# A change to a kernel

A Trainium2 kernel in Tile. Each change is traced through the code before it is run; then its result is given, and at the end why.

## The inputs

From the reference program:

~~~python
D_MODEL = 1024
BATCH = 1
SEQ = 512
DEPTH = 1
N_MIXERS = 2
RMS_EPS = 1e-6
MLA_HEADS = 8
QK_NOPE_DIM = 128
QK_ROPE_DIM = 64
V_HEAD_DIM = 128
Q_LORA_RANK = 384
KV_LORA_RANK = 256
ROPE_THETA = 10000.0
Q_BLOCK = 128
MLA_WIDTH = MLA_HEADS * V_HEAD_DIM
MLA_QK_DIM = QK_NOPE_DIM + QK_ROPE_DIM
MLA_IN_WIDTH = Q_LORA_RANK + KV_LORA_RANK + QK_ROPE_DIM + MLA_WIDTH
HYENA_WIDTH = D_MODEL
HYENA_ORDER = 2
SHORT_CONV = 3
POS_EMB_DIM = 33
POS_BANDS = (POS_EMB_DIM - 1) // 2
FILTER_HIDDEN = 64
N_DIRS = 2
DECAY_TARGET = 1e-2
FAST_DECAY_PCT = 0.3
SLOW_DECAY_PCT = 1.5
MIN_DECAY = math.log(DECAY_TARGET) / SLOW_DECAY_PCT
MAX_DECAY = math.log(DECAY_TARGET) / FAST_DECAY_PCT
FILTER_OUT_GAIN = 0.05
HYENA_IN_WIDTH = (HYENA_ORDER + 1) * HYENA_WIDTH + HYENA_WIDTH
GLA_HEADS = 4
GLA_DK = D_MODEL // 2
GLA_DV = D_MODEL
GLA_GATE_RANK = 16
GLA_TAU = 16.0
GLA_CHUNK = 64
DSA_HEADS = 8
DSA_HEAD_DIM = 128
DSA_LATENT = 256
IDX_HEADS = 8
IDX_DIM = 64
DSA_TOPK = 256
def setup_inputs(seed=0):
    out = dict(first_inputs(seed))
    for name, value in second_inputs(seed + 1).items():
        if name != "x":
            out[name + "_2"] = value
    return out
def setup_inputs(seed=0):
    import zlib
    import numpy as np
    out = dict(_drawn_inputs(seed))
    spreads = {}
    factors = {'l0_norm': 8.0,
     'l0_q_norm': 8.0,
     'l0_kv_norm': 8.0,
     'final_norm': 10.643,
     'gla_w_gate_up_2': 3.104,
     'gla_b_gate_2': 8.0,
     'gla_norm_g_2': 19.182,
     'dsa_kv_norm_g_2': 4.52,
     'norm2_g_2': 8.96}
    for name, (base, spread) in spreads.items():
        noise = np.random.default_rng([zlib.crc32(name.encode()), seed]).standard_normal(out[name].shape)
        drawn = base * np.exp(spread * noise) if base else spread * noise
        out[name] = __import__('jax').numpy.asarray(drawn.astype(out[name].dtype))
    for name, factor in factors.items():
        out[name] = (out[name] * factor).astype(out[name].dtype)
    return out
~~~

## The kernel

This version passes the check below. Parts that the changes do not touch are left out, as marked.

~~~python
import math
from contextlib import ExitStack
import numpy as np
import concourse.bass as bass
import concourse.tile as tile
from concourse import mybir
F32 = mybir.dt.float32
F32R = mybir.dt.float32r
I32 = mybir.dt.int32
U32 = mybir.dt.uint32
AF = mybir.ActivationFunctionType
OP = mybir.AluOpType
AX = mybir.AxisListType
PSUM = bass.MemoryType.PSUM
S = 512
D = 1024
KD = D // 128
EPS = 1e-6
NEG = -3.0e38
MARK = -3.4e38
BIG = -1.0e30
TD = 384
NE = 16384
NA = 28
ACT_G, POOL_U = (), (3,)
POOL_A = True
LAG = 4
PAIRS = ((0, 1, 16), (1, 1, 8), (2, 1, 5), (3, 1, 4), (4, 1, 3), (5, 3, 2), (8, 8, 1))
VEC = {}
# ... lines 30 to 34 left out
NVEC = _n
class Build:
    def __init__(self, tc, ins, out, dbg=None, upto=9):
        self.tc, self.nc, self.i, self.out = tc, tc.nc, ins, out
        self.dbg = dbg or {}
        self.upto = upto
        self.late, self.after = [], []
    def t(self, pool, shape, tag, dt=F32, bufs=None, name=None):
        kw = {} if bufs is None else {"bufs": bufs}
        return pool.tile(list(shape), dt, name=name or tag, tag=tag, **kw)
    def bank(self, name="bank"):
        return self.ps.tile([128, 512], F32, name=name, tag="bank")
    def s2(self, dt=F32, shape=(128, 512), name="s2"):
        return self.ab.tile(list(shape), dt, name=name, tag="s2", bufs=8)
    def col(self, shape=(128, 1), dt=F32):
        return self.cp.tile(list(shape), dt, name="col", tag="col", bufs=24)
    def two_halves(self, name):
        t = [self.xp.tile([128, 2, 8, 256], F32R, name=f"{name}{n}", tag="X") for n in range(2)]
        return [t[0][:, 0], t[1][:, 0]], [t[0][:, 1], t[1][:, 1]]
    def vec(self, name, j):
        c = VEC[name] + j
        return self.vecs[:, c:c + 1]
    def split(self, hi, lo, src, pool=False):
        nc = self.nc
        nc.scalar.activation(hi, src, AF.Copy)
        e = nc.gpsimd if pool else nc.vector
        e.tensor_tensor(lo, src, hi.bitcast(F32), op=OP.subtract)
    def mm3(self, ps, wh, wl, ah, al, first, last):
        mm = self.nc.tensor.matmul
        mm(ps, wh, ah, start=first, stop=False)
        mm(ps, wh, al, start=False, stop=False)
        mm(ps, wl, ah, start=False, stop=last)
    def wraw(self, ap, shape):
        raw = self.ab.tile([128] + list(shape), F32, name="wr", tag="wr", bufs=2)
        self.nc.sync.dma_start(out=raw, in_=ap)
        return raw
    def wload(self, ap, shape, pool=False, raw=None):
        if raw is None:
            raw = self.wraw(ap, shape)
        hi = self.ab.tile([128] + list(shape), F32R, name="wh", tag="wh", bufs=3)
        lo = self.ab.tile([128] + list(shape), F32R, name="wl", tag="wl", bufs=3)
        self.split(hi, lo, raw, pool)
        return hi, lo
    def rsqrt(self, ps, scale, eps_col):
        nc = self.nc
        w = ps.shape[1]
        sd = self.s2(name="sd")[:, :w]
        nc.scalar.activation(sd, ps, AF.Sqrt, bias=eps_col, scale=scale)
        r = self.s2(name="rstd")[:, :w]
        nc.vector.reciprocal(r, sd)
        return r
    def square_sum(self, n):
        nc, acc, ps = self.nc, [], self.bank()
        def product(x, hs, start, stop):
            self.late.append(lambda: nc.tensor.matmul(ps[:, hs], self.ones, x, start=start, stop=stop))
        def add(j, sq, hs=slice(0, 512)):
            if n < 4:
# ... lines 92 to 101 left out
            elif j == 0:
                acc.append(sq)
            else:
                nc.gpsimd.tensor_tensor(acc[0][:, hs], acc[0][:, hs], sq, op=OP.add)
        return ps, add
    def run_late(self, k):
        if k in (2, 5):
            for _ in range((len(self.late) + 1) // 2 if k == 2 else len(self.late)):
                self.late.pop(0)()
    def proj_halves(self, W, hi, lo, evict):
# ... lines 112 to 114 left out
        for j, hss in steps:
# ... lines 116 to 125 left out
            evict(j, hs, ps[:, hs])
    def proj_units(self, W, c0, n, hi, lo, evict, kt=KD, pool=False, raw=None, halves=0):
        ws = [self.wload(W[c0 + j], [kt, 128], pool) for j in range(halves)]
        pss = [self.bank() for _ in ws]
        for hf in range(2):
            hs = slice(256 * hf, 256 * hf + 256)
            for j, ((wh, wl), ps) in enumerate(zip(ws, pss)):
                for k in range(kt):
                    self.mm3(ps[:, hs], wh[:, k], wl[:, k], hi[:, k, hs], lo[:, k, hs], k == 0, k == kt - 1)
                    if not hf:
                        self.run_late(k)
                if hf:
                    evict(j, ps)
                yield
        for j in range(halves, n):
            wh, wl = self.wload(W[c0 + j], [kt, 128], pool and not (raw is not None and j < 2), raw if j == 0 else None)
            ps = self.bank()
            for k in range(kt):
                self.mm3(ps, wh[:, k], wl[:, k], hi[:, k], lo[:, k], k == 0, k == kt - 1)
                self.run_late(k)
                if k == 3:
                    yield
            evict(j, ps)
            yield
    def proj(self, *a, **k):
        for _ in self.proj_units(*a, **k):
            pass
    def flush(self):
        late, self.late = self.late, []
        for f in late:
            f()
    def save(self, name, ap):
        if name in self.dbg:
            self.nc.sync.dma_start(out=self.dbg[name], in_=ap)
    def run(self):
        tc, nc = self.tc, self.nc
        with ExitStack() as es:
            es.enter_context(tc.manual_schedule(engines={mybir.EngineType.PE}))
            pool = lambda name, **k: es.enter_context(tc.tile_pool(name=name, reuse_waits="tile", **k))
# ... lines 165 to 169 left out
            with tc.tile_pool(name="pa", bufs=1, reuse_waits="tile") as self.pa:
# ... lines 171 to 173 left out
            with tc.tile_pool(name="pb", bufs=1, reuse_waits="tile") as self.pb:
# ... lines 175 to 177 left out
            with tc.tile_pool(name="pc", bufs=1, reuse_waits="tile") as self.pc:
                self.phase_c(x3)
    def big(self, dt=F32, name="X"):
        return self.xp.tile([128, 8, 512], dt, name=name, tag="X")
    def consts(self):
        nc, i = self.nc, self.i
        c = self.cp
        self.vecs = c.tile([128, NVEC], F32, name="vecs")
        nc.sync.dma_start(out=self.vecs, in_=i["vecs"])
        self.ones = c.tile([128, 128], F32, name="ones")
        nc.vector.memset(self.ones, 1.0)
        self.eps = c.tile([128, 1], F32, name="eps")
        nc.vector.memset(self.eps, EPS)
        self.eps2 = c.tile([128, 1], F32, name="eps2")
        nc.vector.memset(self.eps2, EPS * EPS)
        self.one = c.tile([128, 1], F32, name="one")
        nc.vector.memset(self.one, 1.0)
    def late_consts(self):
        nc, i = self.nc, self.i
        self.ada_start()
        self.cos = self.pa.tile([128, 512], F32, name="cos", tag="cos", bufs=1)
        self.sin = self.pa.tile([128, 512], F32, name="sin", tag="sin", bufs=1)
        nc.sync.dma_start(out=self.cos, in_=i["cos"])
        nc.sync.dma_start(out=self.sin, in_=i["sin"])
        self.ident = self.cp.tile([128, 128], F32, name="ident")
        nc.sync.dma_start(out=self.ident, in_=i["ident"])
    def ada_start(self):
        nc, i = self.nc, self.i
        crep = self.pa.tile([128, 1024], F32, name="crep", tag="wa", bufs=2)
        nc.sync.dma_start(out=crep, in_=bass.AP(tensor=i["c"].tensor, offset=i["c"].offset,
                                                ap=[[0, 128], [1, 1024]]))
        self.sc = self.pa.tile([128, 1024], F32, name="sc", tag="sc", bufs=1)
        nc.scalar.activation(self.sc, crep, AF.Silu)
        self.ada = [self.cp.tile([128, n], F32, name=f"ada{n}") for n in (16, 32)]
        self.ada_raw = [self.cp.tile([128, n], F32, name=f"ada_raw{n}") for n in (16, 32)]
    def ada_cols(self, j0, j1):
        nc, i = self.nc, self.i
        with self.tc.high_priority(offset=-600):
            for j in range(j0, j1):
                w = self.pa.tile([128, 1024], F32, name="wada", tag="wa", bufs=2)
                nc.sync.dma_start(out=w, in_=i["w_adaT"][j * 128:(j + 1) * 128, :])
                junk = self.pa.tile([128, 1024], mybir.dt.bfloat16, name="junk", tag="junk", bufs=1)
                nc.vector.scalar_tensor_tensor(junk, w, 1.0, self.sc, op0=OP.mult, op1=OP.mult,
                                               accum_out=self.adac(j, self.ada_raw))
    def adac(self, j, t=None, n=1):
        t = t or self.ada
        return t[0][:, j:j + n] if j < 16 else t[1][:, j - 16:j - 16 + n]
    def ada_end(self, part):
        nc = self.nc
# ... lines 227 to 231 left out
        if part:
            n2 = self.vecs[:, VEC["norm2"]:VEC["norm2"] + 8]
            self.a2 = self.cp.tile([128, 8], F32, name="a2")
            nc.vector.scalar_tensor_tensor(self.a2, self.adac(32, n=8), 1.0, n2, op0=OP.add, op1=OP.mult)
            return
        self.a1 = self.cp.tile([128, 8], F32, name="a1")
# ... lines 238 to 241 left out
    def phase_a(self):
# ... lines 243 to 250 left out
        for k in range(KD):
            g = self.vec("l0_norm", k)
            nc.scalar.activation(xh[:, k], xT[:, k], AF.Copy, scale=g)
            nc.vector.scalar_tensor_tensor(xl[:, k], xT[:, k], g, xh[:, k].bitcast(F32),
                                           op0=OP.mult, op1=OP.subtract)
        with self.tc.high_priority(offset=-100):
# ... lines 257 to 264 left out
        sums, held = {}, []
        def ev_c(j, ps):
            nonlocal r0
            if j == 0 and r0 is None:
                def first():
                    nonlocal r0
                    for f in late0:
                        f()
                    r0 = self.rsqrt(s0, 1.0 / D, self.eps)
                    self.late_consts()
                    ev_c(0, ps)
                self.late += [lambda: None, first]
                return
            nc.vector.tensor_tensor(raw[:, j], ps, r0, op=OP.mult)
            if j < 5:
                sq = self.s2(name="sq")
                nc.scalar.activation(sq, raw[:, j], AF.Square)
                if j in (0, 3):
                    sums[j // 3] = self.square_sum(3 if j == 0 else 2)
                held.append(sq)
                if j in (2, 4):
# ... lines 286 to 288 left out
            self.ada_cols(j, j + 1)
        self.proj(i["w_a"], 0, 6, xh, xl, ev_c, pool=POOL_A, raw=w0)
        def ev_g(j, ps):
            z = self.s2(name="z")
            nc.vector.tensor_tensor(z, ps, r0, op=OP.mult)
            nc.scalar.activation(sg[:, j], z, AF.Silu)
            self.ada_cols(6 + 2 * j, 8 + 2 * j)
# ... lines 296 to 298 left out
        c2 = self.pa.tile([128, 2, 512], F32R, name="c2", tag="c2")
        ch = [cc[:, j] for j in range(5)]
        cl = [cc[:, 5 + j] for j in range(3)] + [c2[:, 0], c2[:, 1]]
        for j in range(5):
            g, r = (self.vec("q_norm", j), rq) if j < 3 else (self.vec("kv_norm", j - 3), rk)
            nc.vector.scalar_tensor_tensor(raw[:, j], raw[:, j], g, r, op0=OP.mult, op1=OP.mult)
            self.split(ch[j], cl[j], raw[:, j])
        kph = self.pa.tile([128, 512], F32R, name="kph", tag="kph", bufs=1)
        kpl = self.pa.tile([128, 512], F32R, name="kpl", tag="kpl", bufs=1)
        self.rope(raw[:, 5], kph, kpl)
        sg = self.big(name="sg")
        self.proj(i["w_a"], 6, 8, xh, xl, ev_g, pool=POOL_A)
        o = self.two_halves("o")
        st = {}
        def project(pair):
            wrh, wrl = self.wload(i["w_ur"][pair], [3, 128], True)
            kvh, kvl = self.wload(i["w_ukv"][pair], [2, 512], True)
            pr = self.bank()
            for k in range(3):
                self.mm3(pr, wrh[:, k], wrl[:, k], ch[k], cl[k], k == 0, k == 2)
            t1, t2 = self.s2(name="t1"), self.s2(name="t2")
            for b in range(4):
                nc.scalar.activation(t2[32 * b:32 * b + 32], pr[32 * (b ^ 1):32 * (b ^ 1) + 32], AF.Copy)
            nc.vector.tensor_tensor(t1, pr, self.cos, op=OP.mult)
            nc.vector.tensor_tensor(t2, t2, self.sin, op=OP.mult)
            nc.vector.tensor_tensor(t1, t1, t2, op=OP.add)
            qst = []
            for a in range(2):
                q = self.qk("qst")
                h_ = slice(64 * a, 64 * a + 64)
                l_ = slice(64 - 64 * a, 128 - 64 * a)
                nc.scalar.activation(q[h_], t1[h_], AF.Copy)
                nc.vector.tensor_tensor(q[l_], t1[h_], q[h_].bitcast(F32), op=OP.subtract)
                qst.append(q)
            yield
            vh = self.pa.tile([128, 4, 256], F32R, name="vh", tag="v", bufs=4)
            vl = self.pa.tile([128, 4, 256], F32R, name="vl", tag="v", bufs=4)
            for sj in range(4):
                ps = self.bank()
                sl = slice(128 * sj, 128 * sj + 128)
                for k in range(2):
                    self.mm3(ps[:, :256], ch[3 + k][:, sl], cl[3 + k][:, sl], kvh[:, k, 256:], kvl[:, k, 256:],
                             k == 0, k == 1)
                self.split(vh[:, sj], vl[:, sj], ps[:, :256])
                yield
            wqh, wql = self.wload(i["w_uq"][pair], [3, 256], True)
            for a in range(2):
                cs = slice(128 * a, 128 * a + 128)
                pk = self.bank()
                for k in range(2):
                    self.mm3(pk, kvh[:, k, cs], kvl[:, k, cs], ch[3 + k], cl[3 + k], k == 0, k == 1)
                kh, kl = self.qk("kh"), self.qk("kl")
                self.split(kh, kl, pk)
                yield
                pq = self.bank()
                for k in range(3):
                    self.mm3(pq, wqh[:, k, cs], wql[:, k, cs], ch[k], cl[k], k == 0, k == 2)
                qh, ql = self.qk("qh"), self.qk("ql")
                self.split(qh, ql, pq)
                st[pair, a] = [qh, ql, kh, kl, vh[:, :, cs], vl[:, :, cs], qst[a]]
                yield
        def attend():
            turns, sums = [], []
            for hd in range(8):
                qh, ql, kh, kl, vh, vl, qst = st[hd // 2, hd % 2]
                po = self.bank()
                for half in range(2):
                    ph = self.pa.tile([128, 4, 256], F32R, name="ph", tag="pT", bufs=4)
                    pl = self.pa.tile([128, 4, 256], F32R, name="pl", tag="pT", bufs=4)
                    for u in range(2):
                        ts_ = slice(256 * half + 128 * u, 256 * half + 128 * u + 128)
                        sc = self.bank()
                        self.mm3(sc, qh[:, ts_], ql[:, ts_], kh, kl, True, False)
                        nc.tensor.matmul(sc, qst[:, ts_], kph, start=False, stop=False)
                        nc.tensor.matmul(sc, qst[:, ts_], kpl, start=False, stop=True)
                        p = self.probs(sc, 512, 192 ** -0.5)
                        yield
                        if sums and sums[0][0] <= 4 * hd + 2 * half + u:
                            sums.pop(0)[1]()
                        turns.append(lambda p=p, ph=ph, pl=pl, u=u: self.turn(p, 512, ph, pl, u))
                        if len(turns) > 2:
                            turns.pop(0)()
                    sums.append((4 * hd + 2 * half + 4, lambda po=po, ph=ph, pl=pl, half=half, hd=hd, vh=vh, vl=vl:
                                 weigh(po, ph, pl, half, hd, vh, vl)))
            yield
            for f in turns[:1]:
                f()
            sums.pop(0)[1]()
            yield
            turns[1]()
            yield
            sums.pop(0)[1]()
        def weigh(po, ph, pl, half, hd, vh, vl):
            hs = slice(256 * half, 256 * half + 256)
            for sj in range(4):
                self.mm3(po[:, hs], vh[:, sj], vl[:, sj], ph[:, sj], pl[:, sj], sj == 0, sj == 3)
            og = self.s2(name="og")[:, :256]
            nc.vector.tensor_tensor(og, po[:, hs], sg[:, hd, hs], op=OP.mult)
            self.split(o[0][half][:, hd], o[1][half][:, hd], og)
        def fill():
            for pair in range(1, 4):
                yield from project(pair)
        for _ in project(0):
            pass
        fl = fill()
        for n, _ in enumerate(attend()):
            for _ in range(2 if n % 4 < 2 else 1):
                next(fl, None)
            if n % 3 == 0 and n < 30:
                self.ada_cols(22 + n // 3, 23 + n // 3)
# ... lines 409 to 411 left out
        fe = self.cp.tile([128, 8], F32, name="fe")
# ... lines 413 to 415 left out
        def ev_o(j, hs, ps):
            n = hs.stop - hs.start
            xr = self.ab.tile([128, n], F32, name="xr", tag="xr", bufs=1)
# ... lines 419 to 427 left out
            if j == 7:
                self.late.append(lambda: norm(hs))
            add1(j, qa, hs)
            if hs.start == 0:
                self.ada_cols(32 + 2 * j, 34 + 2 * j)
        def norm(hs):
            if hs.start == 0:
                self.ada_end(0)
                self.hh, self.hl = self.big(F32R, "hh"), self.big(F32R, "hl")
            self.modulate(x1, self.a1, 0, self.rsqrt(s2[:, hs], 1.0 / D, self.eps2), hs)
        def store(hs):
            rs1 = self.rsqrt(s1[:, hs], 1.0 / D, self.eps)
            for k in range(KD):
                t = self.s2(name="x2")[:, :256]
                nc.vector.scalar_tensor_tensor(t, x1[:, k, hs], self.vec("final_norm", k), rs1,
                                               op0=OP.mult, op1=OP.mult)
                nc.scalar.dma_start(out=self.x2d[:, k, hs], in_=t)
                if "x2" in self.dbg:
                    nc.scalar.dma_start(out=self.dbg["x2"][:, k, hs], in_=t)
        self.proj_halves(i["w_o"], *o, ev_o)
        self.ada_end(1)
        for hf in range(2):
            self.after.append(lambda hf=hf: store(slice(256 * hf, 256 * hf + 256)))
    def warm(self, ap):
        self.nc.scalar.activation(self.col(), ap, AF.Sqrt, scale=0.0)
    def modulate(self, x, a, s, r, hs):
        nc = self.nc
        def part(k0):
            for k in range(k0, min(k0 + 3, KD)):
                tmp = self.s2(name="tmp")[:, :256]
                nc.vector.scalar_tensor_tensor(tmp, x[:, k, hs], a[:, k:k + 1], r, op0=OP.mult, op1=OP.mult)
                sh = self.adac(s + k)
                nc.scalar.activation(self.hh[:, k, hs], tmp, AF.Identity, bias=sh)
                nc.vector.scalar_tensor_tensor(self.hl[:, k, hs], tmp, sh, self.hh[:, k, hs].bitcast(F32),
                                               op0=OP.add, op1=OP.subtract)
            if k0 + 3 < KD:
                self.late.append(lambda: part(k0 + 3))
        part(0)
    def rope(self, src, kph, kpl):
        nc = self.nc
        a, b = self.s2(name="ra"), self.s2(name="rb")
        nc.vector.tensor_tensor(a[:64], src[:64], self.cos[:64], op=OP.mult)
        nc.vector.tensor_tensor(b[:64], src[64:], self.sin[64:], op=OP.mult)
        nc.vector.tensor_tensor(a[:64], a[:64], b[:64], op=OP.add)
        for s in (slice(0, 64), slice(64, 128)):
            nc.scalar.activation(kph[s], a[:64], AF.Copy)
        nc.vector.tensor_tensor(kpl[:64], a[:64], kph[:64].bitcast(F32), op=OP.subtract)
        nc.scalar.activation(kpl[64:], kpl[:64].bitcast(F32), AF.Copy)
    def qk(self, name):
        return self.pa.tile([128, 512], F32R, name=name, tag="qk", bufs=16)
# ... lines 478 to 490 left out
    def turn(self, p, w, ph, pl, u):
        tr = self.bank()
        n = w // 128
        for sj in range(n):
            self.nc.tensor.transpose(tr[:, 128 * sj:128 * sj + 128], p[:, 128 * sj:128 * sj + 128], self.ident)
        us = slice(128 * u, 128 * u + 128)
        self.split(ph[:, :n, us], pl[:, :n, us], tr.rearrange("p (s t) -> p s t", t=128)[:, :n])
    def phase_b(self):
        nc, i, tc = self.nc, self.i, self.tc
        hh, hl = self.hh, self.hl
        W = i["w_b"]
        pb = self.pb
        Y = lambda name, dt=F32: pb.tile([128, 8, 512], dt, name=name, tag="Y", bufs=2)
        ckv = pb.tile([128, 4, 512], F32R, name="ckv")
        ch, cl = [ckv[:, 0], ckv[:, 1]], [ckv[:, 2], ckv[:, 3]]
        sel = [pb.tile([128, 256], F32, name="sel0")] + [
            pb.tile([128, 128 * (t + 1)], F32, name=f"sel{t}") for t in range(1, 4)]
        dist = pb.tile([128, 896], F32, name="dist")
# ... lines 509 to 513 left out
        with tc.tile_pool(name="pg", bufs=1, reuse_waits="tile") as pg:
            g2 = lambda name, dt=F32: pg.tile([128, 512], dt, name=name, tag="g2", bufs=15)
            sp = g2("sp")
            iwT = pg.tile([128, 4, 8], F32, name="iwT")
# ... lines 518 to 520 left out
            m64 = pg.tile([128, 128], U32, name="m64")
            nc.sync.dma_start(out=m64, in_=i["m64"])
            la = []
            at = [pg.tile([128, 512], F32, name=f"at{n}") for n in range(1)]
# ... lines 525 to 528 left out
            def index_scores(st, h):
                for tt in (1, 2, 3):
# ... lines 531 to 538 left out
                    if h == 0:
                        nc.vector.tensor_scalar(sel[tt], r[:, :w], wcol, None, op0=OP.mult)
                    else:
                        nc.vector.scalar_tensor_tensor(sel[tt], r[:, :w], wcol, sel[tt], op0=OP.mult, op1=OP.add)
            def iw_turn():
                tr = self.bank()
                for tt in range(4):
                    nc.tensor.transpose(tr[:, 64 * tt:64 * tt + 64], sp[:64, 128 * tt:128 * tt + 128],
                                        self.ident[:64, :64])
                nc.scalar.activation(iwT, tr[:, :256].rearrange("p (t c) -> p t c", c=64)[:, :, 32:40], AF.Copy,
                                     scale=8.0 ** -0.5)
            def ev_i(j, ps):
                if j == 0:
                    nc.scalar.activation(sp, ps, AF.Copy)
                    self.late.append(iw_turn)
                elif j == 1:
                    self.split(ikh, ikl, ps)
                elif j < 4:
                    nc.scalar.activation(raw[j - 2], ps, AF.Copy)
                    sq = self.s2(name="sq")
                    nc.scalar.activation(sq, ps, AF.Square)
                    self.late.append(lambda: nc.tensor.matmul(sums, self.ones, sq, start=(j == 2), stop=(j == 3)))
                else:
                    for a in range(2):
                        st = g2("st", F32R)
                        h_ = slice(64 * a, 64 * a + 64)
                        l_ = slice(64 - 64 * a, 128 - 64 * a)
                        nc.scalar.activation(st[h_], ps[h_], AF.Copy)
                        nc.vector.tensor_tensor(st[l_], ps[h_], st[h_].bitcast(F32), op=OP.subtract)
                        f = lambda st=st, a=a: index_scores(st, 2 * (j - 4) + a)
                        self.late.append(lambda f=f: self.late.append(f))
            self.proj(W, 0, 8, hh, hl, ev_i, pool=True, halves=3)
            rs = []
            for n in (64, 128):
                f = self.s2(name="rsf")
                nc.sync.dma_start(out=f, in_=i[f"rs{n}"])
                rs.append(pg.tile([128, 512], mybir.dt.bfloat16, name=f"rs{n}"))
# ... lines 576 to 590 left out
            def ev_qk(j, ps):
                t = g2("gqk")
                nc.scalar.activation(t, ps, AF.Copy, scale=(128 ** -0.5 if j % 2 == 0 else 1.0))
                qk[j] = t
            def gqk(h):
                def ev(j, ps):
                    ev_qk(2 * h + j, ps)
                yield from self.proj_units(W, 8 + 2 * h, 2, hh, hl, ev)
            for _ in gqk(0):
                pass
            rk = self.rsqrt(sums, 1.0 / 256, self.eps)
            for j in range(2):
# ... lines 603 to 606 left out
            for h in range(4):
                bs = [self.bank() for _ in range(4)]
                for kk in range(2):
                    wh, wl = self.wload(i["w_gv"][h, kk], [4, 256])
                    for tt in range(4):
                        ts_ = slice(128 * tt, 128 * tt + 128)
                        for k in range(4):
                            self.mm3(bs[tt][:, :256], hh[:, 4 * kk + k, ts_], hl[:, 4 * kk + k, ts_], wh[:, k], wl[:, k],
                                     kk == 0 and k == 0, kk == 1 and k == 3)
                for tt in range(4):
                    nc.scalar.activation(gv[:, tt, 256 * h:256 * h + 256], bs[tt][:, :256], AF.Copy)
                if h == 0:
                    self.flush()
            silu = {}
            def ev_r(j, ps):
                t = self.s2(name="silu")
                nc.scalar.activation(t, ps, AF.Silu)
                silu[j] = t
            def fill():
                for h in range(4):
                    if h < 3:
                        yield from gqk(h + 1)
                    def ev(j, ps, h=h):
                        ev_r(2 * h + j, ps)
                    yield from self.proj_units(W, 16 + 2 * h, 2, hh, hl, ev)
            c4 = lambda t: t.rearrange("p (b c) -> p b c", c=128)
            c8 = lambda t: t.rearrange("p (b c) -> p b c", c=64)
            ready = {}
            def decays(h):
                q, k = qk[2 * h], qk[2 * h + 1]
                T = 1.0 / 16
# ... lines 638 to 645 left out
                dec = pg.tile([128, 4], F32, name="dec", tag="dec", bufs=2)
                for t, src, sc, by, e in ((qd, b6, T, q, nc.vector), (ki, b6, -T, k, nc.vector),
# ... lines 648 to 650 left out
                    if t is q2:
                        nc.scalar.activation(dec, c4(q2)[:, :, 127], AF.Copy)
                    e.tensor_tensor(t, t, by, op=OP.mult)
                ready[h] = qd, ki, ke, q2, k2, dec
            def gla(h):
# ... lines 656 to 660 left out
                kt = g2("kt")
                nc.scalar.activation(kt[:, :384], p3[:, :384], AF.Copy)
                for n in range(4):
                    ns = slice(128 * n, 128 * n + 128)
# ... lines 665 to 669 left out
                nc.vector.copy_predicated(c4(a), m64[:, None, :].to_broadcast([128, 4, 128]), c4(p1))
                nc.scalar.activation(c4(a)[:64, :, 64:], c4(p2)[:64, :, 64:], AF.Copy)
                yield
                kv = [self.bank(), self.bank()]
                hs = slice(256 * h, 256 * h + 256)
# ... lines 675 to 677 left out
                S_ = [pg.tile([128, 256], F32, name="S_", tag="S_", bufs=3) for _ in range(3)]
                nc.scalar.activation(S_[0], kv[0][:, :256], AF.Copy)
                for n in (1, 2):
                    nc.vector.scalar_tensor_tensor(S_[n], S_[n - 1], dec[:, n:n + 1],
                                                   kv[n // 2][:, 256 * (n % 2):256 * (n % 2) + 256],
                                                   op0=OP.mult, op1=OP.add)
                yield
                yield
                po = [self.bank(), self.bank()]
                for vt in range(2):
# ... lines 688 to 691 left out
                        if n:
                            nc.tensor.matmul(po[vt][:, ns], S_[n - 1][:, 128 * vt:128 * vt + 128], q2[:, ns],
                                             start=False, stop=True)
                sq = [self.s2(name="sq") for _ in range(2)]
                for vt in range(2):
                    nc.scalar.activation(sq[vt], po[vt], AF.Square)
                yield
                ss = self.bank()
                for vt in range(2):
                    nc.tensor.matmul(ss, self.ones, sq[vt], start=(vt == 0), stop=(vt == 1))
                r = self.rsqrt(ss, 1.0 / 256, self.eps)
                for vt in range(2):
                    j = 2 * h + vt
                    o = self.s2(name="o")
                    nc.vector.scalar_tensor_tensor(o, po[vt], self.vec("gla_norm", j), r, op0=OP.mult, op1=OP.mult)
                    if j not in silu:
                        next(fl)
                    nc.vector.tensor_tensor(o, o, silu[j], op=OP.mult)
                    self.split(ogh[:, j], ogl[:, j], o)
                yield
            fl = fill()
            decays(0)
            while 3 not in qk:
                next(fl)
            for h in range(4):
                for n, _ in enumerate(gla(h)):
                    if n == 0 and h < 3:
                        while 2 * h + 3 not in qk:
                            next(fl)
                        decays(h + 1)
                    next(fl, None)
                    if n % 2:
                        next(fl, None)
            for _ in fl:
                pass
        for tt in (1, 2, 3):
            w = 128 * (tt + 1)
            s = sel[tt]
            cm = self.ab.tile([128, 128], F32, name="cm", tag="xr", bufs=1)
            nc.sync.dma_start(out=cm, in_=i["cm"])
            nc.vector.tensor_tensor(s[:, w - 128:], s[:, w - 128:], cm, op=OP.add)
            for _ in range(16):
                m8 = self.cp.tile([128, 8], F32, name="m8", tag="m8", bufs=4)
                nc.vector.max(m8, s)
                nc.vector.match_replace(s, m8, s, MARK)
            nc.vector.tensor_scalar(s, s, -3.2e38, BIG, op0=OP.is_gt, op1=OP.mult)
            self.save(f"sel{tt}", s)
        sgb = self.big(name="sgb")
        t1 = Y("t1")
        def ev_b(j, ps):
            nc.scalar.activation(sgb[:, j], ps, AF.Sigmoid)
        self.proj(W, 32, 8, hh, hl, ev_b)
        for j in range(8):
            sg = self.s2(name="sga")
            def ev_z(_, ps):
                nc.scalar.activation(sg, ps, AF.Sigmoid)
            def ev_a(_, ps):
                nc.vector.tensor_tensor(t1[:, j], ps, sg, op=OP.mult)
            self.proj(W, 24 + j, 1, hh, hl, ev_z)
            self.proj(i["w_ba"], j, 1, ogh, ogl, ev_a)
        self.save("t1", t1)
        odh, odl = self.big(F32R, "odh"), Y("odl", F32R)
        with tc.tile_pool(name="pd", bufs=1, reuse_waits="tile") as pd:
            st = {}
            qkt = lambda name: pd.tile([128, 512], F32R, name=name, tag="qk", bufs=7)
            def project(pair):
                wh, wl = self.wload(i["w_uk"][pair], [2, 512], True)
                vh = pd.tile([128, 4, 256], F32R, name="vh", tag="v", bufs=4)
                vl = pd.tile([128, 4, 256], F32R, name="vl", tag="v", bufs=4)
                for sj in range(4):
                    ps = self.bank()
                    sl = slice(128 * sj, 128 * sj + 128)
                    for k in range(2):
                        self.mm3(ps[:, :256], ch[k][:, sl], cl[k][:, sl], wh[:, k, 256:], wl[:, k, 256:], k == 0, k == 1)
                    self.split(vh[:, sj], vl[:, sj], ps[:, :256])
                    yield
                for a in range(2):
                    cs = slice(128 * a, 128 * a + 128)
                    pk = self.bank()
                    for k in range(2):
                        self.mm3(pk, wh[:, k, cs], wl[:, k, cs], ch[k], cl[k], k == 0, k == 1)
                    kh, kl = qkt("kh"), qkt("kl")
                    self.split(kh, kl, pk)
                    st[pair, a] = [kh, kl, vh[:, :, cs], vl[:, :, cs]]
                    yield
                    def ev_q(_, ps):
                        qh, ql = qkt("qh"), qkt("ql")
                        self.split(qh, ql, ps)
                        st[pair, a] += [qh, ql]
                    yield from self.proj_units(W, 40 + 2 * pair + a, 1, hh, hl, ev_q)
            def attend():
                turns, sums = [], []
                for hd in range(8):
                    while len(st.get((hd // 2, hd % 2), ())) < 6:
                        next(fl)
                    kh, kl, vh, vl, qh, ql = st[hd // 2, hd % 2]
                    po = self.bank()
                    for half in range(2):
                        ns = 2 * half + 2
                        ph = pd.tile([128, ns, 256], F32R, name="ph", tag=f"pT{half}", bufs=2)
                        pl = pd.tile([128, ns, 256], F32R, name="pl", tag=f"pT{half}", bufs=2)
                        if half:
                            for t in (ph, pl):
                                nc.gpsimd.memset(t[:, 3, :128].bitcast(F32), 0.0)
                        for u in range(2):
                            tt = 2 * half + u
                            w = max(256, 128 * (tt + 1))
                            ts_ = slice(128 * tt, 128 * tt + 128)
                            sc = self.bank()
                            self.mm3(sc[:, :w], qh[:, ts_], ql[:, ts_], kh[:, :w], kl[:, :w], True, True)
                            bias = self.s2(name="bias")
                            nc.gpsimd.tensor_scalar(bias[:, :w], dist[:, 384 - 128 * tt:384 - 128 * tt + w],
                                                    -(2.0 ** -(hd + 1)), 1.0, op0=OP.mult, op1=OP.mult)
                            nc.gpsimd.tensor_tensor(bias[:, :w], bias[:, :w], sel[tt][:, :w], op=OP.add)
                            nc.vector.scalar_tensor_tensor(bias[:, :w], sc[:, :w], 128 ** -0.5, bias[:, :w],
                                                           op0=OP.mult, op1=OP.add)
                            p = self.probs(bias, w, 1.0)
                            yield
                            if sums and sums[0][0] <= 4 * hd + tt:
                                sums.pop(0)[1]()
                            turns.append(lambda p=p, w=w, ph=ph, pl=pl, u=u: self.turn(p, w, ph, pl, u))
                            if len(turns) > 2:
                                turns.pop(0)()
                        sums.append((4 * hd + 2 * half + 4, lambda po=po, ph=ph, pl=pl, half=half, hd=hd, vh=vh, vl=vl:
                                     weigh(po, ph, pl, half, hd, vh, vl)))
                yield
                turns[0]()
                sums.pop(0)[1]()
                yield
                turns[1]()
                yield
                sums.pop(0)[1]()
            def weigh(po, ph, pl, half, hd, vh, vl):
                hs = slice(256 * half, 256 * half + 256)
                n = 2 * half + 2
                for sj in range(n):
                    self.mm3(po[:, hs], vh[:, sj], vl[:, sj], ph[:, sj], pl[:, sj], sj == 0, sj == n - 1)
                if half:
                    self.split(odh[:, hd], odl[:, hd], po)
            def fill():
                for pair in range(4):
                    yield from project(pair)
            fl = fill()
            for n, _ in enumerate(attend()):
                next(fl, None)
                if n % 2:
                    next(fl, None)
        yy = self.two_halves("y")
        def ev_y(j, ps):
            y = self.s2(name="y")
            nc.vector.tensor_tensor(y, ps, sgb[:, j], op=OP.mult)
            nc.vector.tensor_tensor(y, y, t1[:, j], op=OP.add)
            for hf in range(2):
                self.split(yy[0][hf][:, j], yy[1][hf][:, j], y[:, 256 * hf:256 * hf + 256])
        self.proj(i["w_bb"], 0, 8, odh, odl, ev_y)
        x3 = self.big(name="x3")
        ss, add = self.square_sum(8)
        def ev_3(j, hs, ps):
            n = hs.stop - hs.start
            xr = self.ab.tile([128, n], F32, name="xr", tag="xr", bufs=1)
            nc.sync.dma_start(out=xr, in_=self.x2d[:, j, hs])
            x = x3[:, j, hs]
            nc.vector.scalar_tensor_tensor(x, ps, self.adac(16 + j), xr, op0=OP.mult, op1=OP.add)
            sq = self.s2(name="sq")[:, :n]
            nc.scalar.activation(sq, x, AF.Square)
            add(j, sq, hs)
            if j == 3:
                self.warm(x[:, :1])
            if j == 7:
                self.late.append(lambda: norm(hs))
        def norm(hs):
            if hs.start == 0:
                self.hh, self.hl = self.big(F32R, "h2h"), self.big(F32R, "h2l")
            self.modulate(x3, self.a2, 24, self.rsqrt(ss[:, hs], 1.0 / D, self.eps), hs)
        self.proj_halves(i["w_out"], *yy, ev_3)
        self.save("x3", x3)
        return x3
    def phase_c(self, x3):
        nc, i, tc, pc = self.nc, self.i, self.tc, self.pc
        hh, hl = self.hh, self.hl
        NT = TD // 128
        gd = tc.dram_tile([TD // 32, 128, 128, 32], F32, name="gates_d")
        x3d = tc.dram_tile([4, 128, 1024], F32, name="x3_d")
        sub = pc.tile([128, 2, 128], F32, name="sub")
        nc.sync.dma_start(out=sub, in_=i["subT"])
        iota = pc.tile([128, 128], F32, name="iota")
        nc.sync.dma_start(out=iota, in_=i["iota"])
        idr = pc.tile([128, 128], F32R, name="idr")
        nc.scalar.activation(idr, self.ident, AF.Copy)
        vals = pc.tile([128, 4, 2, 8, 16], F32, name="vals")
        idxs = pc.tile([128, 4, 2, 8, 16], U32, name="idxs")
        coef = pc.tile([128, 128], F32, name="coef")
        sidx = pc.tile([128, 2, 128], I32, name="sidx")
        at = {}
        def a_units(j):
            wh, wl = au.pop(j, None) or self.wload(i["u"][j], [8, 128], True)
            ps = self.bank()
            for k in range(8):
                self.mm3(ps[:, :TD], wh[:, k], wl[:, k], hh[:, k, :TD], hl[:, k, :TD], k == 0, k == 7)
                if k == 2 and early:
                    au[j + 1] = self.wload(i["u"][j + 1], [8, 128], True)
                yield
            a = pc.tile([128, TD], F32, name="a", tag="a", bufs=NA + 1)
            nc.scalar.activation(a, ps[:, :TD], AF.Gelu)
            at[j] = a
        with tc.tile_pool(name="p1", bufs=1, reuse_waits="tile") as p1:
            def key_scores(q, h, side, S_):
                ps = self.bank()
                for tt in range(4):
                    nc.tensor.matmul(ps[:, 128 * tt:128 * tt + 128], q[:, 128 * tt:128 * tt + 128], sub[:, side],
                                     start=True, stop=True)
                nc.scalar.activation(S_[:, :, side], ps.rearrange("p (t n) -> p t n", n=128), AF.Copy)
                for tt in range(4):
                    self.top16(S_[:, tt, side], vals[:, tt, side, h], idxs[:, tt, side, h])
            S_ = {}
            def ev_q(j, ps):
                h = j // 2
                if j % 2 == 0:
                    S_[h] = p1.tile([128, 4, 2, 128], F32, name="S_", tag="S_", bufs=3)
                q = self.s2(name="q")
                nc.scalar.activation(q, ps, AF.Copy)
                self.late.append(lambda: key_scores(q, h, j % 2, S_[h]))
            self.proj(i["w_q"], 0, 16, hh, hl, ev_q, pool=True, halves=3)
            x3t = [None] * 4
            for tt in range(4):
                t = p1.tile([128, 1024], F32, name="x3t", tag="S_", bufs=3)
                for hf in range(2):
                    ps = self.bank()
                    for k in range(4):
                        nc.tensor.transpose(ps[:, 128 * k:128 * k + 128], x3[:, 4 * hf + k, 128 * tt:128 * tt + 128],
                                            self.ident)
                    nc.scalar.activation(t[:, 512 * hf:512 * hf + 512], ps, AF.Copy)
                nc.scalar.dma_start(out=x3d[tt], in_=t)
            self.flush()
        early, au = True, {0: self.wload(i["u"][0], [8, 128], True)}
        def ahead():
            for j in range(NE // 128):
                yield from a_units(j)
        al = ahead()
        self.pulled = 0
        def pull(n):
            for _ in range(n):
                next(al, None)
                self.pulled += 1
        with tc.tile_pool(name="p2", bufs=1, reuse_waits="tile") as p2:
# ... lines 937 to 940 left out
            for tt in range(NT):
# ... lines 942 to 944 left out
                T = p2.tile([128, 4, 128], F32, name="T", tag="T", bufs=3)
                nc.scalar.activation(T[:, :3], ps[:, :384].rearrange("p (n t) -> p n t", t=128), AF.Copy)
                nc.scalar.activation(T[:, 3], ps[:, :128], AF.Copy, scale=-1.0)
                Ts.append(T)
            def one_hots(g):
                T, t0 = Ts[g // 32], 4 * (g % 32)
                o1 = p2.tile([128, 4, 128], F32, name="o1", tag="o1", bufs=3)
                o2 = p2.tile([128, 4, 128], F32, name="o2", tag="o2", bufs=3)
                if g % 4 in ACT_G:
                    for u in range(4):
                        nc.scalar.activation(o1[:, u], iota, AF.Abs, bias=T[:, 3, t0 + u:t0 + u + 1])
                    nc.scalar.activation(o1, o1, AF.Relu, bias=self.one, scale=-1.0)
                else:
                    nc.vector.tensor_tensor(o1, iota[:, None, :].to_broadcast([128, 4, 128]),
                                            T[:, 0, t0:t0 + 4].unsqueeze(2).to_broadcast([128, 4, 128]),
                                            op=OP.is_equal)
                for u in range(4):
                    e = nc.gpsimd if u in POOL_U else nc.vector
                    e.tensor_scalar(o2[:, u], iota, T[:, 1, t0 + u:t0 + u + 1], T[:, 2, t0 + u:t0 + u + 1],
                                    op0=OP.is_equal, op1=OP.mult)
                return o1, o2
            oh = {0: one_hots(0)}
            for c in range(TD // 32):
                gb = self.xp.tile([128, 128, 32], F32, name="gb", tag="X")
                for g in range(8 * c, 8 * c + 8):
# ... lines 970 to 977 left out
                    nc.scalar.activation(gb[:, :, gs:gs + 4].rearrange("p j t -> p t j"),
                                         ps.rearrange("p (t j) -> p t j", j=128), AF.Copy)
                nc.scalar.dma_start(out=gd[c], in_=gb)
            ia, ib, gt = self.choose(3, 1, vals, idxs)
# ... lines 982 to 985 left out
        spx = self.xp.tile([128, 4, 1024], F32, name="spx", tag="X")
        h2t, ysp, rep, fg = [spx[:, n] for n in range(4)]
        rows = self.xp.tile([128, 4, 1024], F32, name="rows", tag="X")
        for hf in range(2):
            ps = self.bank()
            for k in range(4):
                for n, part in enumerate((hh, hl)):
                    nc.tensor.matmul(ps[:, 128 * k:128 * k + 128], part[:, 4 * hf + k, TD:], idr,
                                     start=(n == 0), stop=(n == 1))
            nc.scalar.activation(h2t[:, 512 * hf:512 * hf + 512], ps, AF.Copy)
        with tc.tile_pool(name="p3", bufs=1, reuse_waits="tile") as p3:
            Y = [self.bank() for _ in range(2 * NT)]
            G = {}
            asp = p3.tile([128, 128], F32, name="asp")
            def gather(e):
                table = i["u_rows"] if e < 128 else i["v"].rearrange("j p d -> (j p) d")
                r = rows[:, e % 4]
                ix = sidx[:, e // 128, e % 128:e % 128 + 1]
                nc.gpsimd.indirect_dma_start(out=r, out_offset=None, in_=table,
                                             in_offset=bass.IndirectOffsetOnAxis(ap=ix, axis=0))
                return e, r
            def sparse(e, r):
                if e < 128:
                    junk = p3.tile([128, 1024], mybir.dt.bfloat16, name="junk", tag="junk", bufs=1)
# ... lines 1010 to 1016 left out
                if e == 0:
                    nc.vector.tensor_scalar(ysp, r, coef[:, 0:1], None, op0=OP.mult)
                else:
                    nc.vector.scalar_tensor_tensor(ysp, r, coef[:, e:e + 1], ysp, op0=OP.mult, op1=OP.add)
            ws = {}
            def weights(j, pool=False):
                if j % 4 == 0:
                    G[j // 4] = p3.tile([128, TD // 32, 128], F32, name="G", tag="G", bufs=2)
                    nc.sync.dma_start(out=G[j // 4], in_=gd[:, :, j:j + 4].rearrange("c p j t -> p c (j t)"))
                w = p3.tile([128, TD], F32, name="w", tag="w", bufs=2)
                c = lambda t: t.rearrange("p (c t) -> p c t", t=32)
                nc.vector.tensor_tensor(c(w), c(at.pop(j)), G[j // 4][:, :, 32 * (j % 4):32 * (j % 4) + 32],
                                        op=OP.mult)
                wh = p3.tile([128, TD], F32R, name="wwh", tag="wwh", bufs=2)
                wl = p3.tile([128, TD], F32R, name="wwl", tag="wwl", bufs=2)
# ... lines 1032 to 1034 left out
            def finish(tt):
                t, xt = rows[:, tt], xts[:, tt]
                if tt == 3:
                    nc.vector.tensor_tensor(t, ysp, rep, op=OP.mult)
                else:
                    for n in range(2):
                        ns = slice(512 * n, 512 * n + 512)
# ... lines 1042 to 1050 left out
            NJ = NE // 128
# ... lines 1052 to 1055 left out
            for j in range(NJ):
# ... lines 1057 to 1063 left out
                for tt in range(NT):
                    ts_ = slice(128 * tt, 128 * tt + 128)
                    for jj in ((j,) if j < NJ - 2 else (j - 1, j)):
                        wh, wl, vh, vl = ws[jj]
                        for n in range(2):
# ... lines 1069 to 1080 left out
                if j == last:
                    xts = self.xp.tile([128, 4, 1024], F32, name="xts", tag="X")
# ... lines 1083 to 1087 left out
                if j == last + 2:
                    assert es == 256 and not got
                    for hf in range(2):
                        ps = self.bank()
                        for k in range(4):
                            dg = p3.tile([128, 128], F32, name="dg", tag="dg", bufs=2)
                            c = 40 + 4 * hf + k
                            nc.vector.tensor_scalar(dg, self.ident, self.adac(c), None, op0=OP.mult)
                            nc.tensor.matmul(ps[:, 128 * k:128 * k + 128], self.ones, dg, start=True, stop=True)
                        nc.scalar.activation(rep[:, 512 * hf:512 * hf + 512], ps, AF.Copy)
                if j == last + 4:
                    finish(3)
# ... lines 1100 to 1102 left out
    def top16(self, s, v, ix):
        nc = self.nc
        for n in range(2):
            m = v[:, 8 * n:8 * n + 8]
            nc.vector.max(m, s)
            nc.vector.max_index(ix[:, 8 * n:8 * n + 8], m, s)
            if n == 0:
                nc.vector.match_replace(s, m, s, MARK)
    def choose(self, t0, n, vals, idxs):
        nc = self.nc
        def lt(shape, name, dt=F32, tag=None):
            return self.p2.tile([128, n] + list(shape), dt, name=name, tag=tag or name, bufs=1)
        flat = lambda t: t.rearrange("p n h k -> p (n h) k")
        m = 8 * n
        v1, v2 = [vals[:, t0:t0 + n, s] for s in (0, 1)]
# ... lines 1118 to 1169 left out
        nc.vector.tensor_tensor(gt, gt, sm.unsqueeze(2).to_broadcast(full), op=OP.mult)
        f = lambda t: t.rearrange("p (n h) k -> p n (h k)", h=8)
        return f(ia), f(ib), f(gt)
def consts_host():
# ... lines 1174 to 1187 left out
def _cols(v):
    v = np.asarray(v).reshape(-1, 128)
    return v.T
def _chunks(w, cw=128):
    k, n = w.shape
    return np.ascontiguousarray(w.reshape(k // 128, 128, n // cw, cw).transpose(2, 1, 0, 3))
def layout(g):
    A = np.asarray
# ... lines 1196 to 1238 left out
def kernel(**inputs):
    import concourse.bacc as _bacc
    from concourse.bass_utils import run_bass_kernel_spmd as _run
    arrays = {f"in_{n}": np.ascontiguousarray(a) for n, a in layout(inputs).items()}
    nc = _bacc.Bacc("TRN2", target_bir_lowering=False, num_devices=1)
    ins = {n[3:]: nc.dram_tensor(n, a.shape, mybir.dt.from_np(a.dtype), kind="ExternalInput").ap()
           for n, a in arrays.items()}
    out = nc.dram_tensor("out_0", (S, D), F32, kind="ExternalOutput").ap()
    with tile.TileContext(nc) as tc:
        Build(tc, ins, out).run()
    r = _run(nc, [arrays], core_ids=[0])
    return r.results[0]["out_0"].reshape(1, S, D)
~~~

## The check

Each version is built for the chip and then run in the instruction-level simulator with its race detector on. The run must end, and the outputs must be finite and agree with the reference within bounds. A version can fail by a data race, a semaphore race, a deadlock, NaN or inf, wrong values, a read of memory that it has not written, or a refusal by the build. The simulator fills memory that was never written with NaN and refuses most reads of bytes that still belong to an earlier tile. Tile gives a tile its slot at its first write; tiles of one tag take their slots in the order in which the code first writes them, while other ready work may be reordered; a deadlock over slots is found when the kernel is built.

## Change 1, to the kernel above

~~~diff
--- before.py
+++ after.py
@@ -739,8 +739,7 @@
         sgb = self.big(name="sgb")
         t1 = Y("t1")
         def ev_b(j, ps):
-            nc.scalar.activation(sgb[:, j], ps, AF.Sigmoid)
-        self.proj(W, 32, 8, hh, hl, ev_b)
+            nc.scalar.activation(sgb[:, j], ps, AF.Copy)
         for j in range(8):
             sg = self.s2(name="sga")
             def ev_z(_, ps):
@@ -831,11 +830,16 @@
             def fill():
                 for pair in range(4):
                     yield from project(pair)
+                yield from self.proj_units(W, 32, 8, hh, hl, ev_b)
             fl = fill()
             for n, _ in enumerate(attend()):
                 next(fl, None)
-                if n % 2:
+                if n % 4 != 3:
                     next(fl, None)
+            for _ in fl:
+                pass
+            for j in range(8):
+                nc.scalar.activation(sgb[:, j], sgb[:, j], AF.Sigmoid)
         yy = self.two_halves("y")
         def ev_y(j, ps):
             y = self.s2(name="y")
~~~

### Trace

1. The diff, hunk by hunk.
 - `ev_b` now writes `AF.Copy` of the bank into `sgb[:, j]` (tag "X") instead of the sigmoid, and `self.proj(W, 32, 8, ...)` leaves its place before the `ev_z`/`ev_a` loop.
 - `fill()` in the "pd" block gains `proj_units(W, 32, 8, hh, hl, ev_b)` after the four pairs. It uses tags "bank", "wh", "wl" and "wr".
 - The pull rule goes from a second `next(fl)` on odd n to one on n % 4 != 3. Pulls per head rise from 6 to 7.
 - A drain of `fl` follows, then eight in-place `AF.Sigmoid` passes over `sgb`.

2. Does `sgb` still hold the right values? `sgb[:, j]` is written by `ev_b`, the drain completes all eight, and the sigmoid follows in code before `ev_y` reads it. SBUF in and out on ScalarE is legal, and elementwise in place is harmless. The values close.

3. Does the "X" order still work? `odh` is now first written (by `weigh` half 1) before `sgb`. `hh` and `hl` stay live until the last sgb unit, while `ogh` and `ogl` are done after `ev_a`. The X buffer count is in the left-out part of `run`. Four tiles are live here, against `hh`, `hl`, `ogh` and `sgb` before. No fault here.

4. The faster pulling changes the PE order, which `manual_schedule(engines={PE})` fixes to code order. Per pair, `project` yields ten times: 1–4 are v (sj 0..3), 5 is k of the even head, 6–7 its q (one bank held across the yield), 8 is k of the odd head, 9–10 its q. For pair p add 10p. `hd` 0 first needs 7 pulls.
 - New totals P: 9, 11, 13, 14 after n = 0..3; 21 after n = 7; 28 after 11; 30, 32, 34, 35 after 12..15; 37, 39, 41 after 16..18.
 - Old totals: 31 after 15; 32, 34, 35 after 16..18.

5. Can the evictions keep up? Tag "qk" has 7 slots and a head takes four tiles, which are released by its last score matmul. Tag "v" has 4, so pair p's `vh` needs pair p-2's tiles released, and those are read until `weigh` half 1 of head 2(p-2)+1. The `sums` thresholds are 4hd+4 and 4hd+6, so that `weigh` for head 3 comes at step 18, after the pulls of n = 18. `turn` T runs at step T+2. A bank is [128, 512] F32, 2 KiB; the Trainium skill's PSUM page gives 8 such banks per partition, so "bank" can have at most 8 slots whatever `run` says.

6. First tight point, pair 2, before `weigh(1, half 1)` at step 10. `ql` of head 3 (seg 20) waits for score 11. Segs 21–24 wait for pair 0's v. k4 (25) waits for a qk slot. That is 6 banks. po1 makes 7. `turn` 7 and score 10 each pass through the eighth. q4 (26) then takes it. `weigh(1, half 1)` needs only po1 and frees v. It squeezes through with 8.

7. Pair 3. After score 15, heads 0–3 are released, and kh4, kl4, qh4, ql4, kh5, kl5, qh5 fill the 7 slots. ql5 waits for score 19, so the bank of seg 30 stays held: `split` still has to read it for `lo`. Segs 31–34 hold four banks until `weigh(3, half 1)`. At n = 15, P = 35: k6 holds a sixth bank. `turn` 13 and score 16 use a seventh and give it back.
 - At n = 16, P = 37: q6's bank is the seventh held, its qk tiles being behind ql5 in the tag.
 - Step 16 then runs `weigh(3, half 0)`, whose first write takes po3, the eighth. Half 0 has no `split`, so po3 lasts until step 18.
 - Next on PE is `turn` 14: `tr = self.bank()` needs a ninth.

8. Could any of the eight be freed? seg 30, k6 and q6 need score 19; segs 31–34 and po3 need `weigh(3, half 1)`. Both lie later on PE than `turn` 14, and PE cannot skip it. Reordering on ACT or DVE does not help, since the blocked writes lack slots. The circle closes.

9. Does the old rule reach the same point? At n = 16, P = 32: seg 30, segs 31–32 and po3 hold 4. By n = 18, P = 35: seg 30, four v, k6 and po3 hold 7, and `weigh(3, half 1)` then frees five. It fits, which agrees with the passing version.

10. Weighing: the value path and the X order show no fault. The bank, qk and v slots form a cycle at step 16 of the attention that no schedule avoids, and it would be found while the kernel is built. The forecast is a deadlock.

Verdict before the run: it deadlocks (chance of passing: 5 in 100).

### Result

The version deadlocked.

~~~text
DeadlockException: Deadlock detected!
Tile xr_7937 (needed by I-7938, InstDMACopy from kernel.py::856) is waiting for a slot of tag 'xr' (without tag= or offset=, a tile's tag is its name) of pool 'ab' (bufs=1); all of that tag's slots are held by xr_7877.
Tile vh_6527 (needed by I-6536, InstActivation from kernel.py::59) is waiting for a slot of tag 'v' of pool 'pd' (bufs=4); all of that tag's slots are held by vh_5910, vh_6213, vl_5911, vl_6214.
Tile ph_6770 (needed by I-6772, InstMemset from kernel.py::794) is waiting for a slot of tag 'pT1' of pool 'pd' (bufs=2); all of that tag's slots are held by ph_6554, pl_6555.
Tile ql_6488 (needed by I-6490, InstTensorTensor from kernel.py::61) is waiting for a slot of tag 'qk' of pool 'pd' (bufs=7); all of that tag's slots are held by kh_6314, kh_6426, kl_6315, kl_6427, qh_6378, qh_6487, ql_6379.
Tile bank_6709 (needed by I-6710, InstMatmult from kernel.py::495) is waiting for a slot of tag 'bank' (without tag= or offset=, a tile's tag is its name) of pool 'ps' (bufs=8); all of that tag's slots are held by bank_6435, bank_6462, bank_6529, bank_6538, bank_6576, bank_6585, bank_6631, bank_6674.
Tile wh_6905 (needed by I-6907, InstActivation from kernel.py::59) is waiting for a slot of tag 'wh' (without tag= or offset=, a tile's tag is its name) of pool 'ab' (bufs=3); all of that tag's slots are held by wh_6523, wh_6746, wh_6810.
Tile wr_7026 (needed by I-7027, InstDMACopy from kernel.py::69) is waiting for a slot of tag 'wr' (without tag= or offset=, a tile's tag is its name) of pool 'ab' (bufs=2); all of that tag's slots are held by wr_6903, wr_6965.
If the tiles on a line above must be live at the same time, raise bufs= for their tag or give some of them another tag.
  line 1251, in kernel: with tile.TileContext(nc) as tc:
~~~

## Trying a fix

Steps 7 and 8 found this cycle: `turn` 14's bank_6709 lacks a slot of 8, ql_6488 (ql5) lacks one of 7, and vh_6527 waits behind four held v tiles. The pull rule `n % 4 != 3` set it off. Restoring `if n % 2:` keeps the added units.

~~~diff
--- before.py
+++ after.py
@@ -835,5 +835,5 @@
             for n, _ in enumerate(attend()):
                 next(fl, None)
-                if n % 4 != 3:
+                if n % 2:
                     next(fl, None)
             for _ in fl:
~~~

The first 40 pulls return to the passing pace. They end after n = 21, and the 16 yields of the eight sgb units take the total to 56 at n = 32, inside the attention. Near n = 22, q6, k7 and q7 hold three banks; po, an sgb unit, a score and a `turn` make at most seven. The sgb evictions need no new slot after the first. The uncounted X slots remain the main risk, a small one. Chance of passing: 89 in 100.

The patched version passed the check.

The run confirms that restoring `if n % 2:` clears the deadlock with the added units kept; the patched version was not run on a chip. The patch cures it. By count the eight gate units end at n = 32, so the drain finds none left. It gives up only the seventh pull per head. "make at most seven" is not proven: any banks inside `probs` are not printed. The phase A attention keeps its six pulls.

## Why change 1 failed

`manual_schedule` fixes the tensor-engine order. A bank may be held across an instruction whose work must come first for its release, but not all eight may be held so when that instruction needs a bank of its own. This follows from the slot rule in the section on the check. The limit of eight banks comes from the message and the PSUM page. Before the change, the six pulls per head protected these lines: they kept the last two v units, k6 and q6 behind `turn` 14, so that it found a free bank.

On a chip. The build stops while the instructions are being ordered, so no program exists and nothing reaches a chip.

The trace in hindsight. The forecast was right. Steps 7 and 8 decided it, and they hold.

Recounted: 37 against 32 units after n = 16, and 41 against 35 after n = 18.

The result settles bufs=8 for "bank", which step 5 had only as an upper limit, and shows that the pair 2 squeeze of step 6 was passed. Step 3 rested on the unprinted "X" count and on where `ogh` and `ogl` live. The patched version keeps the same late first write of `sgb` and passed, so that order holds. The body of `probs` is not printed either.

To carry over. When a change pulls filler units earlier into a fixed tensor-engine order, count at each step the PSUM banks whose evictions wait for slots freed only later in that order, and add the accumulator's own bank.
